# A change to a kernel

A Trainium2 kernel in Tile. Each change is traced through the code before it is run; then its result is given, and at the end why.

## The inputs

From the reference program:

~~~python
D_MODEL = 2048
BATCH = 1
SEQ = 256
DEPTH = 1
D_SSM = 1024
SSM_GROUP = 16
N_SSM_GROUPS = D_SSM // SSM_GROUP
SSM_STATE = 64
DT_MIN = 1e-3
DT_MAX = 1e-1
N_HEADS = 8
HEAD_DIM = 128
D_ATT = N_HEADS * HEAD_DIM
Q_BLOCK = 128
N_BRANCHES = 2
D_IN_PROJ = D_SSM + 3 * D_ATT + N_BRANCHES * D_MODEL
N_EXPERT_GROUPS = 4
EXPERTS_PER_GROUP = 8
N_EXPERTS = N_EXPERT_GROUPS * EXPERTS_PER_GROUP
TOP_K_IN_GROUP = 2
D_FF_EXPERT = 512
EPS = 1e-6
kernel_name = "hybrid_s5_stickbreaking_hmoe_block"
~~~

The reference program's inputs, by name, type and shape:

~~~text
x: float32 [1, 256, 2048]
attn_norm_g: float32 [1, 2048]
w_in: float32 [1, 2048, 8192]
lambda_re: float32 [1, 64, 64]
lambda_im: float32 [1, 64, 64]
log_dt: float32 [1, 64]
ssm_b_re: float32 [1, 64, 64, 16]
ssm_b_im: float32 [1, 64, 64, 16]
ssm_c_re: float32 [1, 64, 16, 64]
ssm_c_im: float32 [1, 64, 16, 64]
ssm_d: float32 [1, 1024]
w_glu: float32 [1, 1024, 1024]
q_norm_g: float32 [1, 128]
k_norm_g: float32 [1, 128]
w_branch_ssm: float32 [1, 1024, 2048]
w_branch_att: float32 [1, 1024, 2048]
w_out: float32 [1, 2048, 2048]
ffn_norm_g: float32 [1, 2048]
router_group_w: float32 [1, 2048, 4]
router_group_b: float32 [1, 4]
router_expert_w: float32 [1, 2048, 32]
router_expert_b: float32 [1, 32]
expert_w_gate: float32 [1, 32, 2048, 512]
expert_w_up: float32 [1, 32, 2048, 512]
expert_w_down: float32 [1, 32, 512, 2048]
~~~

## The kernel

This version passes the check below.

~~~python
import math
from contextlib import ExitStack
import concourse.bass as bass
import concourse.tile as tile
from concourse import mybir
from concourse._compat import with_exitstack
from concourse.masks import make_identity
F32 = mybir.dt.float32
F32R = mybir.dt.float32r
I32 = mybir.dt.int32
AF = mybir.ActivationFunctionType
OP = mybir.AluOpType
AX = mybir.AxisListType
PSUM = bass.MemoryType.PSUM
P = 128
T = 256
D = 2048
EPS = 1e-6
NE = 32
CAP = 32
BIG = 1.0e4
NEG = -1.0e30
MAGIC = 12582912.0
class Meter:
    def __init__(self, eng, load, key):
        self.eng, self.load, self.key = eng, load, key
    def __getattr__(self, name):
        f = getattr(self.eng, name)
        def call(out, *args, **kw):
            n = 1
            for d in out.shape[1:]:
                n *= d
            if self.key == "vec":
                fast = name in ("tensor_scalar", "tensor_copy")
                size = n
                if name == "tensor_reduce":
                    size = 1
                    for d in args[0].shape[1:]:
                        size *= d
                t = 0.065 + size * (0.00055 if fast else 0.00105)
            elif self.key == "act":
                t = 0.1 + n * 0.00085
            elif name == "transpose":
                t = 0.11
            elif args[1].dtype == F32R:
                t = max(n, 256) / 2400.0
            else:
                t = 4 * n / 2400.0 * (out.shape[0] / 128.0)
                if out.shape[0] == P and n <= 256:
                    t += 0.107
            self.load[self.key] += t
            return f(out, *args, **kw)
        return call
@with_exitstack
def hybrid_block(ctx, tc, A, out):
    nc = tc.nc
    load = {"vec": 0.0, "act": 0.0, "pe": 0.0}
    vec = Meter(nc.vector, load, "vec")
    act = Meter(nc.scalar, load, "act")
    pe = Meter(nc.tensor, load, "pe")
    sp, pool = nc.sync, nc.gpsimd
    U = [ctx.enter_context(tc.tile_pool(name=f"u{i}", bufs=1)) for i in range(10)]
    def unit(i, shape, dt, name):
        return U[i].tile(shape, dt, name=name, tag="u")
    def slot(h, shape, dt, name):
        return U[6].tile(shape, dt, name=name, tag=f"h{h}")
    cp = ctx.enter_context(tc.tile_pool(name="cp", bufs=1))
    wctx = ExitStack()
    wp = wctx.enter_context(tc.tile_pool(name="wp", bufs=3))
    pacc = ctx.enter_context(tc.tile_pool(name="pacc", bufs=4, space=PSUM))
    pbg = ctx.enter_context(tc.tile_pool(name="pbg", bufs=2, space=PSUM))
    ctx.enter_context(tc.manual_schedule())
    def acc_tile(name="acc"):
        return pacc.tile([P, 512], F32, name=name, tag="acc")
    def bg_tile(k):
        return pbg.tile([P, 512], F32, name="bg" + "ab"[k], tag="bg" + "ab"[k])
    blocks = []
    def add_block(src, nk, begin, mm, fin):
        blocks.append((src, nk, begin, mm, fin))
    subs = []
    raw_t, hl_t = {}, {}
    def dma(i):
        if i >= len(subs):
            return
        src, s = subs[i][:2]
        raw_t[i] = wp.tile([P, 2, 512], F32, name="raw", tag="raw")
        sp.dma_start(raw_t[i], src[:, 2 * s:2 * s + 2, :])
    def split(i):
        if i >= len(subs):
            return
        raw = raw_t.pop(i)
        h = wp.tile([P, 2, 512], F32R, name="wh", tag="wh")
        l = wp.tile([P, 2, 512], F32R, name="wl", tag="wl")
        act.copy(h, raw)
        vec.tensor_tensor(l, raw, h, op=OP.subtract)
        hl_t[i] = (h, l)
    xh = unit(0, [P, 16, T], F32R, "xh")
    xl = unit(1, [P, 16, T], F32R, "xl")
    xT = unit(4, [P, 16, T], F32, "xT")
    g1 = cp.tile([P, 16], F32, name="g1")
    small = cp.tile([P, 3, 32], F32, name="lamdt")
    dsk = cp.tile([P, 8], F32, name="dsk")
    qkg = cp.tile([P, 2], F32, name="qkg")
    g2 = cp.tile([P, 16], F32, name="g2")
    wrg = cp.tile([P, 16, 36], F32, name="wrg")
    rbias = cp.tile([P, 36], F32, name="rbias")
    ident = cp.tile([P, P], F32, name="ident")
    make_identity(nc, ident)
    ones = cp.tile([P, P], F32, name="ones")
    pool.memset(ones, 1.0)
    uge = cp.tile([P, P], F32, name="uge")
    pool.affine_select(out=uge, in_=ones, pattern=[[-1, P]], compare_op=OP.is_ge, fill=0.0,
                       base=0, channel_multiplier=1)
    ult = cp.tile([P, P], F32, name="ult")
    pool.affine_select(out=ult, in_=ones, pattern=[[1, P]], compare_op=OP.is_gt, fill=0.0,
                       base=0, channel_multiplier=-1)
    nmask = cp.tile([P, P], F32, name="nmask")
    pool.memset(nmask, 0.0)
    pool.affine_select(out=nmask, in_=nmask, pattern=[[1, P]], compare_op=OP.is_gt, fill=NEG,
                       base=0, channel_multiplier=-1)
    iota = cp.tile([P, 32], F32, name="iota")
    pool.iota(iota, pattern=[[1, 32]], base=0, channel_multiplier=0, allow_small_or_imprecise_dtypes=True)
    iotan = cp.tile([P, 32], F32, name="iotan")
    vec.tensor_scalar(iotan, iota, -BIG, None, op0=OP.add)
    desc = cp.tile([P, 8], F32, name="desc")
    vec.tensor_scalar(desc, iota[:, 0:8], -1.0, 8.0, op0=OP.mult, op1=OP.add)
    def rsqrt(y, v, t):
        act.activation(t, v, AF.Sqrt)
        vec.reciprocal(y, t)
        vec.tensor_tensor(t, y, y, op=OP.mult)
        vec.tensor_tensor(t, t, v, op=OP.mult)
        vec.tensor_scalar(t, t, -0.5, 1.5, op0=OP.mult, op1=OP.add)
        vec.tensor_tensor(y, y, t, op=OP.mult)
    rstd = cp.tile([P, 2], F32, name="rstd")
    rstdB = cp.tile([P, T], F32, name="rstdB")
    uy = unit(2, [P, 2, 8, T], F32, "uy")
    uT, yT = uy[:, 0], uy[:, 1]
    prog = {"step": 0}
    def b_orient(src, nk, lh, ll, fin, flag=None):
        st = {}
        def begin():
            if flag:
                need(flag)
            st["a"] = [acc_tile() for _ in range(2)]
        def mm(s, h, l):
            for kk in range(2):
                k = 2 * s + kk
                for t in range(2):
                    a = st["a"][t]
                    tt = slice(t * P, t * P + P)
                    pe.matmul(a, lh(k)[:, tt], h[:, kk], start=(k == 0), stop=False)
                    pe.matmul(a, lh(k)[:, tt], l[:, kk], start=False, stop=False)
                    pe.matmul(a, ll(k)[:, tt], h[:, kk], start=False, stop=(k == nk - 1))
        add_block(src, nk, begin, mm, lambda: fin(st["a"]))
    def a_orient(src, nk, rh, rl, fin, banks, flag=None):
        st = {}
        def begin():
            if flag:
                need(flag)
            st["a"] = banks()
        def mm(s, h, l):
            for kk in range(2):
                k = 2 * s + kk
                for m in range(4):
                    a = st["a"][m][:, 0:T]
                    mc = slice(m * P, m * P + P)
                    pe.matmul(a, h[:, kk, mc], rh(k), start=(k == 0), stop=False)
                    pe.matmul(a, h[:, kk, mc], rl(k), start=False, stop=False)
                    pe.matmul(a, l[:, kk, mc], rh(k), start=False, stop=(k == nk - 1))
        add_block(src, nk, begin, mm, lambda: fin(st["a"]))
    acc4 = lambda: [acc_tile() for _ in range(4)]
    bg4 = lambda: [bg_tile(0), bg_tile(0), bg_tile(1), bg_tile(1)]
    def u_fin(n):
        def f(a):
            for m in range(4):
                vec.tensor_tensor(uT[:, 4 * n + m, :], a[m][:, 0:T], rstdB, op=OP.mult)
            if n == 1:
                prog["u"] = True
        return f
    for n in range(2):
        a_orient(A["win"][n], 16, lambda k: xh[:, k], lambda k: xl[:, k], u_fin(n), bg4 if n == 0 else acc4)
    S = {}
    def qkv_fin(which, half):
        def f(a):
            if which == 0 and half == 0:
                S["vq"] = unit(9, [P, 4, 1024], F32, "vq")
                S["qk"] = unit(3, [P, 2, 2, 1024], F32, "qk")
            if which == 2 and half == 0:
                S["v"] = S["vq"][:, 0:2]
            for t in range(2):
                dst = (S["v"][:, t] if which == 2 else S["qk"][:, which, t])[:, 512 * half:512 * half + 512]
                act.activation(dst, a[t], AF.Copy, scale=rstd[:, t:t + 1])
            prog[("qkv", which, half)] = True
        return f
    for which in range(3):
        for half in range(2):
            b_orient(A["win"][2 + 2 * which + half], 16, lambda k: xh[:, k], lambda k: xl[:, k], qkv_fin(which, half))
    def gate_fin(which, n):
        def f(a):
            if n == 0:
                need("qkT" if which == 1 else "att")
                S["gate", which] = unit(3 if which == 1 else 4, [P, 2, D], F32, f"gate{which}")
            for t in range(2):
                act.activation(S["gate", which][:, t, 512 * n:512 * n + 512], a[t], AF.Sigmoid,
                               scale=rstd[:, t:t + 1])
        return f
    for n in range(4):
        b_orient(A["win"][12 + n], 16, lambda k: xh[:, k], lambda k: xl[:, k], gate_fin(1, n))
    YA = {}
    def att_fin(n):
        def f(a):
            c = slice(512 * n, 512 * n + 512)
            for t in range(2):
                g = S["gate", 1][:, t, c]
                vec.tensor_tensor(g, a[t], g, op=OP.mult)
        return f
    for n in range(4):
        b_orient(A["wba"][n], 8, lambda k: YA[k][0], lambda k: YA[k][1], att_fin(n), "att")
    for n in range(4):
        b_orient(A["win"][8 + n], 16, lambda k: xh[:, k], lambda k: xl[:, k], gate_fin(0, n))
    def glu_fin(n):
        def f(a):
            if n == 0:
                ys = unit(7, [P, 2, 8, T], F32R, "ys")
                S["ys"] = (ys[:, 0], ys[:, 1])
            for m in range(4):
                b = 4 * n + m
                act.activation(uT[:, b], a[m][:, 0:T], AF.Sigmoid)
                vec.tensor_tensor(uT[:, b], uT[:, b], yT[:, b], op=OP.mult)
                act.copy(S["ys"][0][:, b], uT[:, b])
                vec.tensor_tensor(S["ys"][1][:, b], uT[:, b], S["ys"][0][:, b], op=OP.subtract)
        return f
    for n in range(2):
        a_orient(A["wglu"][n], 8, lambda k: S["z"][0][:, k], lambda k: S["z"][1][:, k], glu_fin(n), acc4, "z")
    def ssm_fin(n):
        def f(a):
            c = slice(512 * n, 512 * n + 512)
            if n == 0:
                S["mh"] = unit(0, [P, 16, T], F32R, "mh")
                S["ml"] = unit(1, [P, 16, T], F32R, "ml")
            for t in range(2):
                g = S["gate", 0][:, t, c]
                m = S["gate", 1][:, t, c]
                vec.tensor_tensor(g, a[t], g, op=OP.mult)
                vec.tensor_tensor(m, m, g, op=OP.add)
            for t in range(2):
                later(1, lambda t=t: merge_tr(n, t))
        return f
    def merge_tr(n, t):
        ps = bg_tile(t)
        for i in range(4):
            k = 4 * n + i
            pe.transpose(ps[:, P * i:P * i + P], S["gate", 1][:, t, P * k:P * k + P], ident)
        tt = slice(P * t, P * t + P)
        pv = ps.rearrange("p (i c) -> p i c", i=4)
        act.copy(S["mh"][:, 4 * n:4 * n + 4, tt], pv)
        vec.tensor_tensor(S["ml"][:, 4 * n:4 * n + 4, tt], pv, S["mh"][:, 4 * n:4 * n + 4, tt], op=OP.subtract)
    for n in range(4):
        b_orient(A["wbs"][n], 8, lambda k: S["ys"][0][:, k], lambda k: S["ys"][1][:, k], ssm_fin(n))
    ssq = cp.tile([P, 2, 4], F32, name="ssq")
    def out_fin(n):
        def f(a):
            c = slice(512 * n, 512 * n + 512)
            x2 = S["x2"]
            if n == 0:
                xt2 = unit(2, [P, 4, 4, T], F32, "xt2")
                S["xt2"] = [xt2[:, i] for i in range(4)]
                S["lg"] = [bg_tile(1), bg_tile(1)]
            for t in range(2):
                vec.tensor_tensor(x2[:, t, c], x2[:, t, c], a[t], op=OP.add)
            for t in range(2):
                later(1, lambda t=t: x2_tr(n, t))
            for t in range(2):
                later(2, lambda t=t: route_mm(n, t))
        return f
    def x2_tr(n, t):
        ps = bg_tile(0)
        for i in range(4):
            k = 4 * n + i
            pe.transpose(ps[:, P * i:P * i + P], S["x2"][:, t, P * k:P * k + P], ident)
        act.copy(S["xt2"][n][:, :, P * t:P * t + P], ps.rearrange("p (i c) -> p i c", i=4))
        junk = slot(n, [P, 512], F32, "junk")
        act.activation(junk, S["x2"][:, t, 512 * n:512 * n + 512], AF.Square, accum_out=ssq[:, t, n:n + 1])
    def route_mm(n, t):
        for i in range(4):
            k = 4 * n + i
            pe.matmul(S["lg"][t][:, 0:36], S["xt2"][n][:, i, P * t:P * t + P], wrg[:, k], start=(k == 0), stop=(k == 15))
    for n in range(4):
        b_orient(A["wout"][n], 16, lambda k: S["mh"][:, k], lambda k: S["ml"][:, k], out_fin(n))
    for bi, (src, nk, begin, mm, fin) in enumerate(blocks):
        for s in range(nk // 2):
            subs.append((src, s, nk, begin, mm, fin))
    def x_prep(c):
        ks = slice(4 * c, 4 * c + 4)
        for k in range(4 * c, 4 * c + 4):
            vec.tensor_scalar(xT[:, k], xT[:, k], g1[:, k:k + 1], None, op0=OP.mult)
        act.copy(xh[:, ks], xT[:, ks])
        vec.tensor_tensor(xl[:, ks], xT[:, ks], xh[:, ks], op=OP.subtract)
    sp.dma_start(g1, A["g1"])
    sp.dma_start(xT[:, 0:4], A["xT"][:, 0:4])
    dma(0)
    dma(1)
    for c in range(1, 4):
        sp.dma_start(xT[:, 4 * c:4 * c + 4], A["xT"][:, 4 * c:4 * c + 4])
        if c == 1:
            dma(2)
    x_prep(0)
    split(0)
    dma(3)
    split(1)
    dma(4)
    BC = unit(8, [P, 8, 32, 16], F32, "BC")
    xtok = unit(3, [P, 2, D], F32, "xtok")
    def side_loads():
        pool.dma_start(BC[:, 0:4], A["bc"])
        pool.dma_start(dsk, A["ssm_d"])
        pool.dma_start(qkg, A["qkg"])
        pool.dma_start(g2, A["g2"])
        pool.dma_start(wrg, A["wr"])
        pool.dma_start(rbias, A["rb"])
        prog["side"] = True
    rtmp = cp.tile([P, 3, 2], F32, name="rtmp")
    def init_stats():
        pool.dma_start(small, A["lamdt"])
        pool.dma_start(xtok[:, 0], A["x"][0])
        yield 0
        yield 0
        pool.dma_start(xtok[:, 1], A["x"][1])
        yield 0
        yield 0
        side_loads()
        yield 0
        for t in range(2):
            act.activation(xtok[:, t], xtok[:, t], AF.Square, accum_out=rtmp[:, 0, t:t + 1])
        vec.tensor_scalar(rtmp[:, 1], rtmp[:, 0], 1.0 / D, EPS, op0=OP.mult, op1=OP.add)
        rsqrt(rstd, rtmp[:, 1], rtmp[:, 2])
        yield 2.0
        ps = acc_tile()
        for t in range(2):
            pe.transpose(ps[:, P * t:P * t + P], rstd[:, t:t + 1].to_broadcast([P, P]), ident)
        vec.tensor_copy(rstdB, ps[:, 0:T])
        prog["rsb"] = True
        yield 0.5
        vec.tensor_tensor(wrg, wrg, g2[:, :, None].to_broadcast([P, 16, 36]), op=OP.mult)
        vec.tensor_scalar(qkg[:, 0:1], qkg[:, 0:1], float(P) ** -0.5, None, op0=OP.mult)
        yield 0.8
    coef = [cp.tile([P, 2, 2, 16], F32, name=f"coef{h}") for h in range(2)]
    prod = [cp.tile([P, 2, 2, 16], F32, name=f"prod{h}") for h in range(2)]
    def scan(Vs):
        at = [1, 1]
        while ("V", 0) not in prog:
            yield 0
        yield -1
        while min(at) < P:
            on = [h for h in range(2) if ("V", h) in prog and at[h] < P]
            for h in on:
                X, c = Vs[h], at[h]
                vec.tensor_tensor(prod[h], X[:, c - 1][:, :, None, :].to_broadcast([P, 2, 2, 16]), coef[h], op=OP.mult)
            for k in range(2):
                for h in on:
                    X, c = Vs[h], at[h]
                    vec.tensor_tensor(X[:, c], X[:, c], prod[h][:, k], op=OP.add)
            for h in on:
                at[h] += 1
            yield 1 if on else 0
        prog["scan"] = True
    def ssm():
        sm = unit(7, [P, 40, 32], F32, "sm")
        smi = cp.tile([P, 32], I32, name="smi")
        cnt = [0]
        def new():
            cnt[0] += 1
            return sm[:, cnt[0] - 1]
        def tt(o, a, b, op):
            vec.tensor_tensor(o, a, b, op=op)
            return o
        def mul(a, b, o=None):
            return tt(new() if o is None else o, a, b, OP.mult)
        def dexp(x):
            xc, n, r, p = new(), new(), new(), new()
            vec.tensor_scalar(xc, x, -87.0, 88.0, op0=OP.max, op1=OP.min)
            vec.tensor_scalar(n, xc, 1.0 / math.log(2.0), MAGIC, op0=OP.mult, op1=OP.add)
            vec.tensor_scalar(n, n, -MAGIC, None, op0=OP.add)
            vec.scalar_tensor_tensor(r, n, -0.693359375, xc, op0=OP.mult, op1=OP.add)
            vec.scalar_tensor_tensor(r, n, 2.12194440e-4, r, op0=OP.mult, op1=OP.add)
            vec.tensor_scalar(p, r, 1.0 / 5040, None, op0=OP.mult)
            for c in (1.0 / 720, 1.0 / 120, 1.0 / 24, 1.0 / 6, 0.5, 1.0):
                vec.scalar_tensor_tensor(p, p, c, r, op0=OP.add, op1=OP.mult)
            vec.tensor_scalar(p, p, 1.0, None, op0=OP.add)
            vec.tensor_scalar(n, n, 127.0, 8388608.0, op0=OP.add, op1=OP.mult)
            vec.tensor_copy(smi, n)
            return mul(p, smi.bitcast(F32))
        lr, li, ldt = small[:, 0], small[:, 1], small[:, 2]
        dt = dexp(ldt)
        yield 2.5
        mag = dexp(mul(lr, dt))
        yield 2.5
        th, n, r, sn, sh = mul(li, dt), new(), new(), new(), new()
        vec.tensor_scalar(n, th, 1.0 / (2 * math.pi), MAGIC, op0=OP.mult, op1=OP.add)
        vec.tensor_scalar(n, n, -MAGIC, None, op0=OP.add)
        vec.scalar_tensor_tensor(r, n, -6.28125, th, op0=OP.mult, op1=OP.add)
        vec.scalar_tensor_tensor(r, n, -(2 * math.pi - 6.28125), r, op0=OP.mult, op1=OP.add)
        vec.tensor_scalar(r, r, 3.1415925, -3.1415925, op0=OP.min, op1=OP.max)
        act.activation(sn, r, AF.Sin)
        act.activation(sh, r, AF.Sin, scale=0.5)
        cs = mul(sh, sh)
        vec.tensor_scalar(cs, cs, -2.0, 1.0, op0=OP.mult, op1=OP.add)
        ar, ai = mul(mag, cs), mul(mag, sn)
        yield 2.5
        den, t = mul(lr, lr), mul(li, li)
        tt(den, den, t, OP.add)
        vec.reciprocal(den, den)
        nr = new()
        vec.tensor_scalar(nr, ar, -1.0, None, op0=OP.add)
        cr, ci, t2 = mul(nr, lr), mul(ai, lr), new()
        tt(cr, cr, mul(ai, li, t), OP.add)
        tt(ci, ci, mul(nr, li, t2), OP.subtract)
        mul(cr, den, cr)
        mul(ci, den, ci)
        a2r, a2i = mul(ar, ar), mul(ar, ai)
        tt(a2r, a2r, mul(ai, ai, t), OP.subtract)
        vec.tensor_scalar(a2i, a2i, 2.0, None, op0=OP.mult)
        for h in range(2):
            hs = slice(16 * h, 16 * h + 16)
            vec.tensor_copy(coef[h][:, 0, 0], a2r[:, hs])
            vec.tensor_copy(coef[h][:, 0, 1], a2i[:, hs])
            vec.tensor_scalar(coef[h][:, 1, 0], a2i[:, hs], -1.0, None, op0=OP.mult)
            vec.tensor_copy(coef[h][:, 1, 1], a2r[:, hs])
        yield 3.5
        def bc(a):
            return a[:, :, None].to_broadcast([P, 32, 16])
        bre, bim, t1, t2 = (BC[:, 4 + i] for i in range(4))
        BBD = unit(9, [P, 4, 32, 32], F32, "BBD")
        CBD = unit(5, [P, 4, 32, 32], F32, "CBD")
        pool.memset(BBD.rearrange("p a b c -> p (a b c)"), 0.0)
        pool.memset(CBD.rearrange("p a b c -> p (a b c)"), 0.0)
        def diag(X, s, g):
            return X[64 * g:64 * g + 64, s, :, 16 * g:16 * g + 16]
        def part(a, g):
            return a[64 * g:64 * g + 64]
        while "side" not in prog:
            yield 0
        Br, Bi, Cr, Ci = (BC[:, i] for i in range(4))
        tt(t1, Br, bc(cr), OP.mult)
        tt(t2, Bi, bc(ci), OP.mult)
        tt(bre, t1, t2, OP.subtract)
        yield 1.8
        tt(t1, Bi, bc(cr), OP.mult)
        tt(t2, Br, bc(ci), OP.mult)
        tt(bim, t1, t2, OP.add)
        for g in range(2):
            act.copy(diag(BBD, 0, g), part(bre, g))
            act.copy(diag(BBD, 1, g), part(bim, g))
        yield 1.8
        for (s, x0, x1, op) in ((2, bre, bim, OP.subtract), (3, bim, bre, OP.add)):
            tt(t1, x0, bc(ar), OP.mult)
            tt(t2, x1, bc(ai), OP.mult)
            for g in range(2):
                tt(diag(BBD, s, g), part(t1, g), part(t2, g), op)
            yield 2.4
        for g in range(2):
            act.copy(diag(CBD, 0, g), part(Cr, g))
            act.mul(diag(CBD, 1, g), part(Ci, g), -1.0)
        tt(t1, Cr, bc(ar), OP.mult)
        tt(t2, Ci, bc(ai), OP.mult)
        for g in range(2):
            tt(diag(CBD, 2, g), part(t1, g), part(t2, g), OP.subtract)
        yield 2.4
        tt(t1, Cr, bc(ai), OP.mult)
        tt(t2, Ci, bc(ar), OP.mult)
        for g in range(2):
            vec.scalar_tensor_tensor(diag(CBD, 3, g), part(t1, g), -1.0, part(t2, g), op0=OP.mult, op1=OP.subtract)
        yield 2.4
        yield 0
        BT = unit(4, [P, 8, 4, P], F32, "BT")
        for b in range(8):
            ps = bg_tile(1)
            for s in range(4):
                pe.transpose(ps[:, P * s:P * s + P], BBD[:, s, 4 * b:4 * b + 4, :].rearrange("p a c -> p (a c)"), ident)
            act.copy(BT[:, b], ps.rearrange("p (s c) -> p s c", s=4))
            yield 0.7
        CB = cp.tile([P, 8, 32], F32, name="CB")
        ps = bg_tile(1)
        for b in range(8):
            for j in range(4):
                for s in range(2):
                    pe.matmul(ps[32 * j:32 * j + 32, 32 * b:32 * b + 32], BBD[:, s, 4 * b + j], CBD[:, s, 4 * b + j],
                              start=(s == 0), stop=(s == 1), tile_position=(0, 32 * j))
            if b % 4 == 3:
                yield 1.0
        act.copy(CB, ps[:, 0:T].rearrange("p (b c) -> p b c", b=8))
        while "u" not in prog:
            yield 0
        yield 0
        Vs = [unit(7 + h, [P, P, 2, 16], F32, f"Vs{h}") for h in range(2)]
        gens.insert(1, scan(Vs))
        for b in range(8):
            tiles = [bg_tile(0), bg_tile(0), bg_tile(1), bg_tile(1)]
            for ri in range(2):
                for (s, par) in ((2 + ri, 0), (ri, 1)):
                    for j in range(4):
                        js = slice(32 * j, 32 * j + 32)
                        pe.matmul(tiles[j][:, P * ri:P * ri + P], BT[js, b, s], uT[js, b, par::2],
                                  start=(par == 0), stop=(par == 1), tile_position=(32 * j, 0))
            for j in range(4):
                src = tiles[j][:, 0:T].rearrange("p (r c) -> p c r", r=2)
                dst = Vs[b // 4][:, :, :, 4 * (b % 4) + j]
                act.copy(dst, src)
            if b % 4 == 3:
                prog["V", b // 4] = True
            yield 0
        while "scan" not in prog:
            yield 0
        yield 0
        for b in range(8):
            ps = bg_tile(0)
            X = Vs[b // 4]
            for par in (1, 0):
                for si in range(3 if par == 0 else 2):
                    for j in range(4):
                        js = slice(32 * j, 32 * j + 32)
                        i = 4 * (b % 4) + j
                        if par == 1:
                            pe.matmul(ps[js, P:2 * P], CBD[:, si, 4 * b + j], X[:, :, si, i],
                                      start=(si == 0), stop=(si == 1), tile_position=(0, 32 * j))
                        elif si == 0:
                            pe.matmul(ps[js, 0:P], CB[js, b], uT[js, b, 0::2], start=True, stop=False,
                                      tile_position=(32 * j, 32 * j))
                        else:
                            pe.matmul(ps[js, 1:P], CBD[:, 1 + si, 4 * b + j], X[:, 0:P - 1, si - 1, i],
                                      start=False, stop=(si == 2), tile_position=(0, 32 * j))
            pt = lambda a: a.rearrange("p (c t) -> p t c", t=2)
            vec.scalar_tensor_tensor(pt(yT[:, b]), pt(uT[:, b]), dsk[:, b:b + 1],
                                     ps[:, 0:T].rearrange("p (t c) -> p t c", t=2), op0=OP.mult, op1=OP.add)
            yield 0.4
        prog["y"] = True
        zz = unit(5, [P, 2, 8, T], F32R, "zz")
        S["z"] = (zz[:, 0], zz[:, 1])
        c0 = math.sqrt(2.0 / math.pi) * 0.044715
        for b in range(0, 8, 2):
            y, w = yT[:, b:b + 2], uT[:, b:b + 2]
            act.activation(w, y, AF.Square)
            vec.scalar_tensor_tensor(w, w, 1.0 / 0.044715, y, op0=OP.add, op1=OP.mult)
            act.activation(w, w, AF.Tanh, scale=c0)
            vec.tensor_scalar(y, y, 0.5, None, op0=OP.mult)
            vec.scalar_tensor_tensor(y, w, 1.0, y, op0=OP.add, op1=OP.mult)
            act.copy(S["z"][0][:, b:b + 2], y)
            vec.tensor_tensor(S["z"][1][:, b:b + 2], y, S["z"][0][:, b:b + 2], op=OP.subtract)
            yield 2.0
        prog["z"] = True
    hst = cp.tile([P, 3, 2, 2, 8], F32, name="hst")
    def attention():
        while ("qkv", 1, 1) not in prog:
            yield 0
        yield 0
        qk = S["qk"]
        for a in range(2):
            for t in range(2):
                sq = S["vq"][:, 2 + t].rearrange("p (h d) -> p h d", h=8)
                act.activation(S["vq"][:, 2 + t], qk[:, a, t], AF.Square)
                vec.tensor_reduce(hst[:, 0, a, t], sq, axis=AX.X, op=OP.add)
                yield 1.1
        vec.tensor_scalar(hst[:, 0], hst[:, 0], 1.0 / P, EPS, op0=OP.mult, op1=OP.add)
        rsqrt(hst[:, 1], hst[:, 0], hst[:, 2])
        yield 1.5
        yield 0
        for a in range(2):
            for t in range(2):
                q3 = qk[:, a, t].rearrange("p (h d) -> p h d", h=8)
                vec.tensor_tensor(q3, q3, hst[:, 1, a, t][:, :, None].to_broadcast([P, 8, P]), op=OP.mult)
                yield 1.1
        yield 0
        QT = [slot(h, [P, 2, T], F32, f"qkT{h}") for h in range(8)]
        for h in range(8):
            ps = bg_tile(1)
            for a in range(2):
                for t in range(2):
                    pe.transpose(ps[:, T * a + P * t:T * a + P * t + P], qk[:, a, t, P * h:P * h + P], ident)
            for a in range(2):
                act.activation(QT[h][:, a], ps[:, T * a:T * a + T], AF.Copy, scale=qkg[:, a:a + 1])
            yield 0.6
        prog["qkT"] = True
        AT = unit(4, [P, 2, 2, 2, 3, P], F32, "AT")
        gens.insert(0, heads(QT, AT[:, 0], (0, 2)))
        gens.insert(1, heads(QT, AT[:, 1], (4, 6)))
    def heads(QT, at, firsts):
        while ("qkv", 2, 1) not in prog:
            yield 0
        if firsts[0]:
            yield -3
        v = S["v"]
        z, e = at[:, 0], at[:, 1]
        zf, ef = (a.rearrange("p i a b -> p i (a b)") for a in (z, e))
        for h0 in firsts:
            for i in range(2):
                h = h0 + i
                ps = bg_tile(1)
                pe.matmul(ps[:, 0:T], QT[h][:, 1, 0:P], QT[h][:, 0], start=True, stop=True)
                pe.matmul(ps[:, T:T + P], QT[h][:, 1, P:T], QT[h][:, 0, P:T], start=True, stop=True)
                act.copy(zf[:, i, P:T], ps[:, P:T])
                vec.tensor_tensor(z[:, i, 0:3:2], ps[:, 0:384].rearrange("p (a b) -> p a b", a=3)[:, 0:3:2],
                                  nmask[:, None, :].to_broadcast([P, 2, P]), op=OP.add)
                yield 0
            act.activation(ef, zf, AF.Abs)
            act.activation(ef, ef, AF.Exp, scale=-1.0)
            act.activation(ef, ef, AF.Ln, bias=1.0)
            yield -2
            vec.scalar_tensor_tensor(ef, zf, 0.0, ef, op0=OP.max, op1=OP.add)
            yield 0
            for i in range(2):
                ps = bg_tile(0)
                pe.matmul(ps[:, 0:T], uge, ef[:, i, 0:T], start=True, stop=False)
                pe.matmul(ps[:, P:T], ones, ef[:, i, T:384], start=False, stop=True)
                pe.matmul(ps[:, T:384], uge, ef[:, i, T:384], start=True, stop=True)
                vec.tensor_tensor(zf[:, i], zf[:, i], ps[:, 0:384], op=OP.subtract)
                yield 0
            act.activation(ef, zf, AF.Exp)
            yield -2
            ps = bg_tile(1)
            for i in range(2):
                vs = slice(P * (h0 + i), P * (h0 + i) + P)
                pe.matmul(ps[:, T * i:T * i + T], v[:, 0, vs], ef[:, i, 0:T], start=True, stop=False)
                pe.matmul(ps[:, T * i + P:T * i + T], v[:, 1, vs], ef[:, i, T:384], start=False, stop=True)
            for i in range(2):
                y = slot(h0 + i, [P, 2, T], F32R, f"ya{h0 + i}")
                act.copy(y[:, 0], ps[:, T * i:T * i + T])
                vec.tensor_tensor(y[:, 1], ps[:, T * i:T * i + T], y[:, 0], op=OP.subtract)
                YA[h0 + i] = (y[:, 0], y[:, 1])
            yield 0
        if len(YA) == 8:
            prog["att"] = True
    ring = [U[i] for i in (8, 5, 7, 4, 3, 1)]
    pieces = [(e, i) for e in range(NE) for i in range(6)]
    ptile = {}
    nextp = [0]
    def load_piece():
        n = nextp[0]
        if n >= len(pieces):
            return
        e, i = pieces[n]
        tl = ring[n % len(ring)].tile([P, 4, 1024], F32, name="ew", tag="u")
        if i < 4:
            sp.dma_start(tl, A["wgu"][e][:, 4 * i:4 * i + 4, :])
        else:
            sp.dma_start(tl, A["wd"][e][:, 4 * (i - 4):4 * (i - 4) + 4, :])
        ptile[e, i] = tl
        nextp[0] += 1
    gens = [init_stats(), attention(), ssm()]
    pend = []
    def later(d, f):
        pend.append((prog["step"] + d, f))
    def run_pend():
        k = 0
        while k < len(pend):
            if pend[k][0] <= prog["step"]:
                pend.pop(k)[1]()
            else:
                k += 1
    def need(flag):
        while flag not in prog:
            assert gens
            for g in list(gens):
                if next(g, None) is None:
                    gens.remove(g)
    SLACK = 2.0
    rest = {}
    load["vec"] = load["act"] = load["pe"] = 0.0
    nsub = len(subs)
    first_out = nsub - 32
    for i in range(nsub):
        prog["step"] = i
        src, s, nk, begin, mm, fin = subs[i]
        if i == 7:
            need("rsb")
        if i in (1, 3, 5):
            x_prep((i + 1) // 2)
        split(i + 2)
        dma(i + 5)
        if s == 0:
            begin()
        h, l = hl_t.pop(i)
        mm(s, h, l)
        run_pend()
        if s == nk // 2 - 1:
            fin()
        for g in list(gens):
            while rest.get(g, 0) <= i:
                if load["vec"] > load["pe"] + SLACK or load["act"] > load["pe"] + SLACK:
                    break
                c = next(g, None)
                if c is None:
                    gens.remove(g)
                    break
                if c <= 0:
                    rest[g] = i + 1 - c
        load["vec"] = max(load["vec"], load["pe"] - SLACK)
        load["act"] = max(load["act"], load["pe"] - SLACK)
        if i == first_out - 24:
            S["x2"] = unit(9, [P, 2, D], F32, "x2")
            for t in range(2):
                sp.dma_start(S["x2"][:, t], A["x"][t])
        if i >= first_out + 2 and i % 5 == 0 and nextp[0] < 5:
            load_piece()
    while pend:
        prog["step"] += 1
        run_pend()
    x2 = S["x2"]
    wctx.close()
    rt = ctx.enter_context(tc.tile_pool(name="rt", bufs=1, reuse_waits="tile"))
    w2 = ctx.enter_context(tc.tile_pool(name="w2", bufs=1, reuse_waits="tile"))
    ring.append(w2)
    r2 = cp.tile([P, 4, 2], F32, name="r2")
    vec.tensor_reduce(r2[:, 0], ssq, axis=AX.X, op=OP.add)
    vec.tensor_scalar(r2[:, 1], r2[:, 0], 1.0 / D, EPS, op0=OP.mult, op1=OP.add)
    rsqrt(r2[:, 2], r2[:, 1], r2[:, 3])
    rs2 = r2[:, 2]
    lg = rt.tile([P, 2, 36], F32, name="lgs")
    for t in range(2):
        vec.scalar_tensor_tensor(lg[:, t], S["lg"][t][:, 0:36], rs2[:, t:t + 1], rbias, op0=OP.mult, op1=OP.add)
    R1 = rt.tile([P, 12, 2], F32, name="R1")
    R4 = rt.tile([P, 3, 2, 4], F32, name="R4")
    R8 = rt.tile([P, 6, 2, 8], F32, name="R8")
    R32 = rt.tile([P, 5, 2, 4, 8], F32, name="R32")
    def bcl(a, n):
        return a[:, :, None].to_broadcast([P, 2, n])
    def first_max(oh, x, m, tmp, one, n):
        vec.tensor_reduce(m, x, axis=AX.X, op=OP.max)
        vec.tensor_tensor(tmp, x, bcl(m, n), op=OP.is_equal)
        vec.tensor_tensor(tmp, tmp, desc[:, None, 8 - n:8].to_broadcast([P, 2, n]), op=OP.mult)
        vec.tensor_reduce(one, tmp, axis=AX.X, op=OP.max)
        vec.tensor_tensor(oh, tmp, bcl(one, n), op=OP.is_equal)
    gl = lg[:, :, 0:4]
    oh_g = R4[:, 0]
    first_max(oh_g, gl, R1[:, 0], R4[:, 1], R1[:, 1], 4)
    vec.tensor_tensor(R4[:, 2], gl, bcl(R1[:, 0], 4), op=OP.subtract)
    act.activation(R4[:, 2], R4[:, 2], AF.Exp)
    el4 = lg[:, :, 4:36].rearrange("p t (g e) -> p t g e", g=4)
    ohb = oh_g[:, :, :, None].to_broadcast([P, 2, 4, 8])
    vec.tensor_tensor(R32[:, 0], el4, ohb, op=OP.mult)
    el = R8[:, 0]
    vec.tensor_reduce(el, R32[:, 0].rearrange("p t g e -> p t e g"), axis=AX.X, op=OP.add)
    oh1, oh2 = R8[:, 1], R8[:, 2]
    first_max(oh1, el, R1[:, 2], R8[:, 3], R1[:, 3], 8)
    vec.scalar_tensor_tensor(el, oh1, NEG, el, op0=OP.mult, op1=OP.add)
    first_max(oh2, el, R1[:, 4], R8[:, 3], R1[:, 5], 8)
    vec.tensor_tensor(R8[:, 4], oh1, oh2, op=OP.add)
    vec.tensor_tensor(R32[:, 1], ohb, R8[:, 4][:, :, None, :].to_broadcast([P, 2, 4, 8]), op=OP.mult)
    vec.tensor_tensor(R1[:, 6], R1[:, 4], R1[:, 2], op=OP.subtract)
    act.activation(R1[:, 6], R1[:, 6], AF.Exp)
    M = R32[:, 1].rearrange("p t g e -> p t (g e)")
    rk = bg_tile(1)
    pe.matmul(rk[:, 0:32], ult, M[:, 0], start=True, stop=True)
    pe.matmul(rk[:, 32:64], ult, M[:, 1], start=True, stop=False)
    pe.matmul(rk[:, 32:64], ones, M[:, 0], start=False, stop=True)
    pe.matmul(rk[:, 64:96], ones, M[:, 0], start=True, stop=False)
    pe.matmul(rk[:, 64:96], ones, M[:, 1], start=False, stop=True)
    vec.tensor_reduce(R1[:, 7], R4[:, 2], axis=AX.X, op=OP.add)
    vec.tensor_reduce(R1[:, 8], R4[:, 2], axis=AX.X, op=OP.max)
    vec.tensor_scalar(R1[:, 9], R1[:, 6], 1.0, None, op0=OP.add)
    vec.tensor_tensor(R1[:, 9], R1[:, 9], R1[:, 7], op=OP.mult)
    vec.reciprocal(R1[:, 9], R1[:, 9])
    vec.tensor_tensor(R1[:, 9], R1[:, 9], R1[:, 8], op=OP.mult)
    vec.tensor_tensor(R1[:, 10], R1[:, 9], R1[:, 6], op=OP.mult)
    vec.tensor_tensor(oh1, oh1, bcl(R1[:, 9], 8), op=OP.mult)
    vec.tensor_tensor(oh2, oh2, bcl(R1[:, 10], 8), op=OP.mult)
    vec.tensor_tensor(R8[:, 5], oh1, oh2, op=OP.add)
    vec.tensor_tensor(R32[:, 2], ohb, R8[:, 5][:, :, None, :].to_broadcast([P, 2, 4, 8]), op=OP.mult)
    G = R32[:, 2].rearrange("p t g e -> p t (g e)")
    rank = rk[:, 0:64].rearrange("p (t e) -> p t e", t=2)
    slotv = R32[:, 3].rearrange("p t g e -> p t (g e)")
    vec.scalar_tensor_tensor(slotv, M, -BIG, rank, op0=OP.mult, op1=OP.add)
    Go = R32[:, 4].rearrange("p t g e -> p t (g e)")
    vec.scalar_tensor_tensor(Go, rank, float(CAP), G, op0=OP.is_ge, op1=OP.mult)
    OV = rt.tile([P, 3, 32], F32, name="OV")
    vec.tensor_scalar(OV[:, 0], rk[:, 64:96], float(CAP), None, op0=OP.is_gt)
    vec.tensor_copy(OV[:, 1], OV[:, 0])
    sh = 1
    while sh < 32:
        vec.tensor_copy(OV[:, 2], OV[:, 1])
        vec.tensor_tensor(OV[:, 1, sh:], OV[:, 2, sh:], OV[:, 2, :32 - sh], op=OP.add)
        sh *= 2
    ovn = rt.tile([P, 1], F32, name="ovn")
    vec.tensor_copy(ovn, OV[:, 1, 31:32])
    vec.tensor_tensor(OV[:, 1], OV[:, 1], OV[:, 0], op=OP.mult)
    OL = rt.tile([1, 32, 32], F32, name="OL")
    one_row = lambda a: a[0:1, None, :].to_broadcast([1, 32, 32])
    io1 = rt.tile([1, 32], F32, name="io1")
    vec.tensor_scalar(io1, iota[0:1], 1.0, None, op0=OP.add)
    vec.tensor_tensor(OL, one_row(OV[:, 1]), io1[:, :, None].to_broadcast([1, 32, 32]), op=OP.is_equal)
    vec.tensor_tensor(OL, OL, one_row(iota), op=OP.mult)
    olf = rt.tile([1, 33], F32, name="olf")
    vec.tensor_reduce(olf[:, 1:33], OL, axis=AX.X, op=OP.add)
    vec.tensor_copy(olf[:, 0:1], ovn[0:1])
    oli = rt.tile([1, 33], I32, name="oli")
    vec.tensor_copy(oli, olf)
    accv = unit(0, [P, 2, D], F32, "accv")
    XB = unit(2, [P, 2, 16, P], F32, "XB")
    XE = [None, None]
    SC = [None, None]
    def gather(q):
        EQ = slot(0, [P, 2, 4, 32], F32, "EQ")
        SL = slot(1, [P, 2, P], F32, "SL")
        es = slice(4 * q, 4 * q + 4)
        vec.tensor_tensor(EQ, slotv[:, :, es][:, :, :, None].to_broadcast([P, 2, 4, 32]),
                          iotan[:, None, None, :].to_broadcast([P, 2, 4, 32]), op=OP.is_equal)
        EQf = EQ.rearrange("p t e c -> p t (e c)")
        for t in range(2):
            vec.tensor_scalar(SL[:, t], EQf[:, t], rs2[:, t:t + 1], None, op0=OP.mult)
        vec.tensor_tensor(EQ, EQ, G[:, :, es][:, :, :, None].to_broadcast([P, 2, 4, 32]), op=OP.mult)
        X = XB[:, q % 2]
        for k4 in range(4):
            ps = bg_tile(0)
            for i in range(4):
                k = 4 * k4 + i
                for t in range(2):
                    pe.matmul(ps[:, P * i:P * i + P], x2[:, t, P * k:P * k + P], SL[:, t], start=(t == 0), stop=(t == 1))
            vec.tensor_tensor(X[:, 4 * k4:4 * k4 + 4], ps.rearrange("p (i c) -> p i c", i=4),
                              g2[:, 4 * k4:4 * k4 + 4, None].to_broadcast([P, 4, P]), op=OP.mult)
        ps = bg_tile(1)
        for t in range(2):
            pe.transpose(ps[:, P * t:P * t + P], EQf[:, t], ident)
        sc = slot(2 + q % 2, [P, T], F32, "sc")
        act.copy(sc, ps[:, 0:T])
        XE[q % 2], SC[q % 2] = X, sc
    Y4 = [None]
    def expert(e):
        q, i = divmod(e, 4)
        X = XE[q % 2]
        gu = acc_tile()
        for k in range(16):
            w = ptile[e, k // 4]
            for j in range(4):
                pe.matmul(gu[32 * j:32 * j + 32, 0:T], X[:, k, 32 * i:32 * i + 32], w[:, k % 4, T * j:T * j + T],
                          start=(k == 0), stop=(k == 15), tile_position=(0, 32 * j))
            if k % 4 == 3:
                load_piece()
        sg = slot(4 + e % 2, [P, P], F32, "sg")
        act.activation(sg, gu[:, 0:P], AF.Silu)
        vec.tensor_tensor(sg, sg, gu[:, P:T], op=OP.mult)
        ht = bg_tile(1)
        pe.transpose(ht[:, 0:P], sg, ident)
        hT = slot(6 + e % 2, [P, P], F32, "hT")
        act.copy(hT, ht[:, 0:P])
        dn = acc_tile()
        for j in range(4):
            w = ptile[e, 4 + j // 2].rearrange("p a b -> p (a b)").rearrange("p (j c) -> p j c", j=2)
            for c in range(4):
                pe.matmul(dn[32 * c:32 * c + 32, :], hT[:, 32 * j:32 * j + 32], w[:, j % 2, 512 * c:512 * c + 512],
                          start=(j == 0), stop=(j == 3), tile_position=(0, 32 * c))
            if j % 2 == 1:
                load_piece()
        if i == 0:
            Y4[0] = rt.tile([P, D], F32, name="Y4")
        for c in range(4):
            dst, srcp = Y4[0][32 * i:32 * i + 32, 512 * c:512 * c + 512], dn[32 * c:32 * c + 32, :]
            if c % 2:
                vec.tensor_copy(dst, srcp)
            else:
                act.copy(dst, srcp)
    def scatter(q):
        for t in range(2):
            for n in range(4):
                ps = acc_tile()
                pe.matmul(ps, SC[q % 2][:, P * t:P * t + P], Y4[0][:, 512 * n:512 * n + 512], start=True, stop=True)
                c = slice(512 * n, 512 * n + 512)
                vec.tensor_tensor(accv[:, t, c], (x2 if q == 0 else accv)[:, t, c], ps, op=OP.add)
    while nextp[0] < len(ring):
        load_piece()
    gather(0)
    for e in range(NE):
        expert(e)
        if e % 4 == 2 and e < NE - 4:
            gather(e // 4 + 1)
        if e % 4 == 3:
            scatter(e // 4)
    XO = unit(3, [P, 16, T], F32, "XO")
    WO = [unit(u, [P, 4, 1024], F32, f"WO{u}") for u in (4, 5, 7, 2)]
    hO = unit(8, [P, 2, 512], F32, "hO")
    hOT = unit(1, [P, 4, T], F32, "hOT")
    novr = nc.values_load(oli[0:1, 0:1], min_val=0, max_val=15)
    with tc.For_i(0, novr) as it:
        er = nc.values_load(oli[0:1, bass.ds(it + 1, 1)], min_val=0, max_val=NE - 1)
        gp = [acc_tile() for _ in range(4)]
        for k4 in range(4):
            sp.dma_start(WO[k4], A["wgu"][bass.ds(er, 1), :, 4 * k4:4 * k4 + 4, :].rearrange("a p k c -> p (a k) c"))
            for t in range(2):
                ps = bg_tile(0)
                for i in range(4):
                    k = 4 * k4 + i
                    pe.transpose(ps[:, P * i:P * i + P], x2[:, t, P * k:P * k + P], ident)
                vec.tensor_tensor(XO[:, 4 * k4:4 * k4 + 4, P * t:P * t + P], ps.rearrange("p (i c) -> p i c", i=4),
                                  g2[:, 4 * k4:4 * k4 + 4, None].to_broadcast([P, 4, P]), op=OP.mult)
            for i in range(4):
                k = 4 * k4 + i
                for t in range(2):
                    for hf in range(2):
                        pe.matmul(gp[2 * t + hf], XO[:, k, P * t:P * t + P], WO[k4][:, i, 512 * hf:512 * hf + 512],
                                  start=(k == 0), stop=(k == 15))
        for t in range(2):
            for hf in range(2):
                g4 = gp[2 * t + hf].rearrange("p (j s c) -> p j s c", j=2, s=2)
                h4 = hO[:, t, T * hf:T * hf + T].rearrange("p (j c) -> p j c", j=2)
                act.activation(h4, g4[:, :, 0], AF.Silu, scale=rs2[:, t:t + 1])
                vec.scalar_tensor_tensor(h4, g4[:, :, 1], rs2[:, t:t + 1], h4, op0=OP.mult, op1=OP.mult)
            ps = bg_tile(1)
            for j in range(4):
                pe.transpose(ps[:, P * j:P * j + P], hO[:, t, P * j:P * j + P], ident)
            vec.tensor_copy(hOT[:, :, P * t:P * t + P], ps.rearrange("p (j c) -> p j c", j=4))
        for j2 in range(2):
            sp.dma_start(WO[j2], A["wd"][bass.ds(er, 1), :, 4 * j2:4 * j2 + 4, :].rearrange("a p k c -> p (a k) c"))
        for t in range(2):
            for n in range(4):
                ps = acc_tile()
                for j in range(4):
                    w = WO[j // 2].rearrange("p a b -> p (a b)").rearrange("p (j c) -> p j c", j=2)
                    pe.matmul(ps, hOT[:, j, P * t:P * t + P], w[:, j % 2, 512 * n:512 * n + 512],
                              start=(j == 0), stop=(j == 3))
                c = slice(512 * n, 512 * n + 512)
                vec.scalar_tensor_tensor(accv[:, t, c], ps, Go[:, t, bass.ds(er, 1)], accv[:, t, c],
                                         op0=OP.mult, op1=OP.add)
    for t in range(2):
        sp.dma_start(out[t], accv[:, t])
def _layout(inputs):
    import numpy as np
    g = {k: np.asarray(v) for k, v in inputs.items()}
    c = np.ascontiguousarray
    def tiles(w):
        k, n = w.shape
        return c(w.reshape(k // P, P, n // 512, 512).transpose(2, 1, 0, 3))
    def pair(a):
        return a.reshape(32, 2, 64, -1).transpose(1, 2, 0, 3).reshape(P, 32, -1)
    x = g["x"].reshape(T, D)
    out = {
        "x": c(x.reshape(2, P, D)),
        "xT": c(x.T.reshape(16, P, T).transpose(1, 0, 2)),
        "g1": c(g["attn_norm_g"].reshape(16, P).T),
        "win": tiles(g["w_in"][0]),
        "lamdt": c(np.stack([pair(g["lambda_re"][0])[..., 0], pair(g["lambda_im"][0])[..., 0],
                             pair(np.repeat(g["log_dt"][0][:, None], 64, 1))[..., 0]], 1)),
        "bc": c(np.stack([pair(g["ssm_b_re"][0]), pair(g["ssm_b_im"][0]),
                          pair(g["ssm_c_re"][0].transpose(0, 2, 1)), pair(g["ssm_c_im"][0].transpose(0, 2, 1))], 1)),
        "ssm_d": c(g["ssm_d"].reshape(8, P).T),
        "qkg": c(np.stack([g["q_norm_g"][0], g["k_norm_g"][0]], 1)),
        "wglu": tiles(g["w_glu"][0]),
        "wbs": tiles(g["w_branch_ssm"][0]),
        "wba": tiles(g["w_branch_att"][0]),
        "wout": tiles(g["w_out"][0]),
        "g2": c(g["ffn_norm_g"].reshape(16, P).T),
        "wr": c(np.concatenate([g["router_group_w"][0], g["router_expert_w"][0]], 1).reshape(16, P, 36).transpose(1, 0, 2)),
        "rb": c(np.broadcast_to(np.concatenate([g["router_group_b"][0], g["router_expert_b"][0]])[None], (P, 36))),
        "wgu": c(np.stack([g["expert_w_gate"][0].reshape(NE, 16, P, 4, P), g["expert_w_up"][0].reshape(NE, 16, P, 4, P)], 4)
                 .transpose(0, 2, 1, 3, 4, 5).reshape(NE, P, 16, 1024)),
        "wd": c(g["expert_w_down"][0].reshape(NE, 4, P, D).transpose(0, 2, 1, 3).reshape(NE, P, 8, 1024)),
    }
    return out
def kernel(**inputs):
    import concourse.bacc as _bacc
    import concourse.tile as _tile
    from concourse.bass_utils import run_bass_kernel_spmd as _run
    arrays = _layout(inputs)
    nc = _bacc.Bacc("TRN2", target_bir_lowering=False, num_devices=1)
    aps = {n: nc.dram_tensor(n, a.shape, mybir.dt.from_np(a.dtype), kind="ExternalInput").ap() for n, a in arrays.items()}
    out = nc.dram_tensor("out", (2, P, D), F32, kind="ExternalOutput").ap()
    with _tile.TileContext(nc) as tc:
        hybrid_block(tc, aps, out)
    r = _run(nc, [arrays], core_ids=[0])
    return r.results[0]["out"].reshape(1, T, D)
~~~

## The check

Each version is built for the chip and then run in the instruction-level simulator with its race detector on. The run must end, and the outputs must be finite and agree with the reference within bounds. A version can fail by a data race, a semaphore race, a deadlock, NaN or inf, wrong values, a read of memory that it has not written, or a refusal by the build. The simulator fills memory that was never written with NaN and refuses most reads of bytes that still belong to an earlier tile. Tile gives a tile its slot at its first write; tiles of one tag take their slots in the order in which the code first writes them, while other ready work may be reordered; a deadlock over slots is found when the kernel is built. The race detector takes semaphore waits and drains, with what follows from them, as order. Queue order serves between TensorE's matmuls and transposes, except in the row-tile case below; on another engine it does not order a compute instruction's write after an earlier compute instruction's read, whatever the distance. It also counts as data races, when nothing orders them, two engines on one PSUM bank and 32-partition quadrant, reads included; two matmuls from different row tiles of one tiling mode into one bank and quadrant; and two Pool instructions in which different Q7 cores both read or both write the same 16 partitions, the cores being counted from each operand's start partition. A wait on an engine's compute instruction covers its earlier compute instructions. Most reads of SBUF or PSUM bytes last written under another tensor's name are refused, padding included.

## Change 1, to the kernel above

~~~diff
--- before.py
+++ after.py
@@ -362,6 +362,8 @@
                     vec.tensor_tensor(X[:, c], X[:, c], prod[h][:, k], op=OP.add)
             for h in on:
                 at[h] += 1
+            if len(on) == 1:
+                load["vec"] += 0.4
             yield 1 if on else 0
         prog["scan"] = True
     def ssm():
@@ -580,6 +582,8 @@
                 act.activation(QT[h][:, a], ps[:, T * a:T * a + T], AF.Copy, scale=qkg[:, a:a + 1])
             yield 0.6
         prog["qkT"] = True
+        while ("V", 1) not in prog:
+            yield 0
         AT = unit(4, [P, 2, 2, 2, 3, P], F32, "AT")
         gens.insert(0, heads(QT, AT[:, 0], (0, 2)))
         gens.insert(1, heads(QT, AT[:, 1], (4, 6)))
~~~

### Trace

1. Hunk 1, in `scan`: after `at[h] += 1`, `load["vec"] += 0.4` whenever `len(on) == 1`. It touches only the Python dict; no instruction, tile, bank or semaphore. Hunk 2, in `attention`: after `prog["qkT"] = True`, a loop `while ("V", 1) not in prog: yield 0` before `AT = unit(4, ...)`. It touches the trace order of users of U[4] (tag `u`, one buffer).

2. Hunk 1, effect. `load["vec"]` is read only in the budget test and its `max` updates, so the change moves where generators resume. One single-half step costs about 0.132 + 2 x 0.099 = 0.33 by the Meter; now 0.73. A sub adds 12 matmuls x 512/2400 = 2.56 to `pe`, and `split` adds about 1.14 to `vec`, leaving 1.4: about 4 scan steps a sub before, about 2 now.

3. First trips. `u` is set in step 15. `ssm` then inserts `scan` at index 1; with `init_stats` gone the order is `[attention, scan, ssm]`. V yields 0 after each b, so b=3 falls about four subs after b=0 and sets `("V", 0)`. `scan` does `yield -1`, which gives `ssm` a little more, then runs until `vec > pe + 2`. `ssm` comes next and meets the same break. Half 0 needs 127 steps: about 30 subs before, about 60 now. So V can stand at b=5 or so well past step 47, when `attention` starts.

4. Question: can AT overtake BT in U[4]? The order there begins xT, BT, AT, gate0. BT's last readers are V's `pe.matmul(tiles[j]..., BT[js, b, s], ...)`. If heads wrote AT before those were traced, ACT's `act.copy(zf...)` would wait for a release that later PE and ACT work must supply, and V's own bank copies lie behind it on ACT. Without hunk 2 the slower scan would make this likely. With it, `("V", 1)` is set at b=7 after the last matmul and copy, and only then are heads inserted. Closed by `while ("V", 1) not in prog`.

5. Question: can the new wait spin for ever on the host? V needs `u` (set by step 15) and `side` (set by `init_stats`), never attention. In the main loop the 0 sets `rest[g] = i + 1`, one visit a sub. `need("qkT")` in `gate_fin(1, 0)` at step 71 ends because the flag is set before the wait. `need("att")` at step 96 ignores load and calls every generator once a round: `ssm` makes one b a round, V ends, heads enter, `att` is set. `if c is None` is not triggered by `yield 0`. Once half 0 is at 128 and V1 absent, `on` is empty and `scan` yields 0, so it does not block either.

6. Other one-buffer units under the delay. U[9]: BBD is last read in CB, before `scan` exists, so BBD to vq is unmoved; x2 comes at i = 168 - 24 = 144, after `att` at 96. U[3]: gate1 waits on `qkT`. U[4]: gate0 follows `need("att")`. U[7] and U[8]: sm and BC are read before V; ys comes after `z`, forced by `need("z")` at 144; the ring starts at 170. U[5]: zz follows `y`. U[2]: xt2 is taken in the out blocks, after glu. U[6]: ya h replaces qkT h after its reads in the same heads pass.

7. PSUM. `bga` and `bgb` have two buffers each. V fills four tiles and copies them out before its yield; QT and every heads stage also read their tile out before yielding. CB holds `ps` across a yield, but it precedes `scan`, so hunk 1 cannot move it, and attention up to `qkT` is unchanged at that time. At `need("qkT")` the held acc tiles are in another tag. Each reuse of a bank has an ACT or VectorE reader between, so row tiles of V do not meet another tile's writes unordered.

8. Values: the scan's vector arithmetic is the same and `X[:, c - 1]` order per half is kept. An inflated `vec` after a forced `need` only holds generators back until `need("z")` runs the remainder.

9. Weighing: no instruction is added. The riskiest moved access is AT's first write after BT, closed by the new wait on `("V", 1)`; the remaining flags bound every later reuse. The forecast is a pass, with small doubt over trace interleavings not counted in full.

Verdict before the run: it passes the check (chance of passing: 90 in 100).

### Result

The version passed the check.

## Why change 1 passed

A near version deadlocked:

~~~text
DeadlockException: Deadlock detected!
Tile AT_2071 (needed by I-2260, InstTensorCopy from kernel.py::52) is waiting for a slot of tag 'u' of pool 'u4' (bufs=1); all of that tag's slots are held by BT_909.
Tile raw_2272 (needed by I-2273, InstDMACopy from kernel.py::87) is waiting for a slot of tag 'raw' (without tag= or offset=, a tile's tag is its name) of pool 'wp' (bufs=3); all of that tag's slots are held by raw_2193, raw_2217, raw_2241.
If the tiles on a line above must be live at the same time, raise bufs= for their tag or give some of them another tag.
  line 966, in kernel: with _tile.TileContext(nc) as tc:
~~~

From that version to this one:

~~~diff
--- before.py
+++ after.py
@@ -583,4 +583,6 @@
             yield 0.6
         prog["qkT"] = True
+        while ("V", 1) not in prog:
+            yield 0
         AT = unit(4, [P, 2, 2, 2, 3, P], F32, "AT")
         gens.insert(0, heads(QT, AT[:, 0], (0, 2)))
~~~

The easiest place to break is U[4], one buffer under tag `u`, used in turn by xT, BT, AT and gate0, and later by expert weights. Hunk 1 of change 1 adds no instruction; by adding 0.4 to `load["vec"]` it delays `ssm`, whose loop reads BT in `pe.matmul(tiles[j]..., BT[js, b, s], ...)` for b = 0 to 7.

The near version differs only in lacking `while ("V", 1) not in prog: yield 0`. Its message says AT, needed by I-2260, an InstTensorCopy, waits for the slot held by BT. That instruction is likely `act.copy(zf[:, i, P:T], ps[:, P:T])`, AT's first write. BT is freed only after its last reader. Those matmuls were likely issued later, with `act.copy(dst, src)` behind the blocked copy on ACT, so the banks they need could not be emptied. The second line, raw waiting in `wp`, fits: `split` also runs on ACT, so the weight tiles stop being freed.

With the wait, `prog["V", 1]` is set at b = 7, after the last BT matmul and copy, and only then are `heads` inserted. The rule, that a one-buffer slot passes on only when its holder's readers are done, is inferred from the check's text and the message.

On a chip. No chip run of this version is shown, and a pass in the simulator leaves that open.

The trace in hindsight. The forecast was right. Step 4 decided it, and the near version's message confirms its question: AT did wait on BT. Step 3's "b=3 falls about four subs after b=0" recounts to three at the earliest, since each `yield 0` sets `rest` to `i + 1`; nothing depends on it. The other counts hold: 2.56 a sub, 0.33 and 0.73 a scan step, steps 71, 96, 144 and 170. Step 3's place for V, "b=5 or so", was an estimate, and the message does not give b. The pass settles, in the simulator, the doubt about trace interleavings and the host loop of step 5, which ends.

To carry over. When a change alters the pacing of generators that share a one-buffer tag, check that the last reader of the earlier tile is traced before the first write of the next, by a flag and not by load estimates.
